# A change to a kernel

A Trainium2 kernel in Tile for eight cores. Each change is traced through the code before it is run; then its result is given, and at the end why.

## The inputs

From the reference program:

~~~python
D_MODEL = 1024
BATCH = 1
SEQ = 1024
DEPTH = 1
DEC_BATCH = 1
DEC_SEQ = 512
PAST_LEN = 128
N_ATT_HEADS = 4
ATT_QK_DIM = 64
ATT_V_DIM = 2 * ATT_QK_DIM
ATT_QK_WIDTH = N_ATT_HEADS * 2 * ATT_QK_DIM
ATT_WIDTH = N_ATT_HEADS * ATT_V_DIM
Q_BLOCK = 128
REL_BUCKETS = 32
REL_MAX_DIST = 128
SSM_D_INNER = D_MODEL
SSM_HEAD_DIM = 64
SSM_HEADS = SSM_D_INNER // SSM_HEAD_DIM
SSM_GROUPS = 2
SSM_HEADS_PER_GROUP = SSM_HEADS // SSM_GROUPS
SSM_STATE = 64
SSM_CONV = 3
SSM_CHUNK = 128
CONV_CH = SSM_D_INNER + 2 * SSM_GROUPS * SSM_STATE
IN_WIDTH = 2 * ATT_QK_WIDTH + ATT_WIDTH + SSM_D_INNER + CONV_CH + 2 * SSM_HEADS
N_EXPERTS = 16
CAPACITY_FACTOR = 2
EXPERT_FF = D_MODEL
PLE_DIM = 256
EPS = 1e-6
kernel_name = 'hybrid_diffattn_ssd_ec_encoder'
~~~

## The kernel

This version passes the check below. Parts that the changes do not touch are left out, as marked.

~~~python
import contextlib
import numpy as np
import ml_dtypes
import concourse.bass as bass
import concourse.tile as tile
from concourse import mybir
BF = mybir.dt.bfloat16
F16 = mybir.dt.float16
F32 = mybir.dt.float32
ALU = mybir.AluOpType
ACT = mybir.ActivationFunctionType
AX = mybir.AxisListType
EPS = 1e-6
# ... lines 14 to 26 left out
def _consts():
    i = np.arange(128)
    ident = np.eye(128)
# ... lines 30 to 42 left out
    oh1 = np.zeros((128, W1))
    for x in range(W1):
        oh1[_bucket(x - 1151), x] = 1
    oh2 = np.zeros((128, W2))
    for x in range(W2):
        oh2[_bucket(255 - x), x] = 1
    far_l = np.zeros((128, 128))
    far_r = np.zeros((128, 1536))
# ... lines 51 to 67 left out
    iota_r = np.tile(i[None, :], (128, 1))
    cb = np.concatenate([ident, gt, lt, le, ge, np.ones((128, 128)), iota_r, bmask, oh1, oh2, far_l, far_r], 1)
    q = np.arange(127)
    thr = np.concatenate([[0.0], 2.0 ** (-16 + q // 8) * (1 + (q % 8) / 8), [1.0]])
    wid = thr[1:] - thr[:-1]
    dlo = np.diff(np.concatenate([[0.0], thr[:-1]]))
    dwd = np.diff(np.concatenate([[0.0], wid]))
    cols = np.stack([i, i % 64, np.full(128, -0.5), thr[:-1], -thr[:-1], dlo, dwd, -i], 1).astype(float)
    fold = (i[:, None] % 64 == i[None, :] % 64) * 1.0
    cf = np.concatenate([ident, le, ge, np.ones((128, 128)), fold, cols], 1)
    return cb.astype(ml_dtypes.bfloat16), onehot.astype(np.float16), cf.astype(np.float32)
def kernel(tc, ins, outs):
    nc = tc.nc
    V, S, G, T, SY = nc.vector, nc.scalar, nc.gpsimd, nc.tensor, nc.sync
    RG = [list(range(8))]
# ... lines 83 to 86 left out
    pid = SY.partition_id()
    ds = bass.ds
# ... lines 89 to 93 left out
    def dbg(name, ap):
        if not DEBUG:
            return
        sh = list(ap.shape)
        d = nc.dram_tensor(name, sh, ap.dtype)
        SY.dma_start(out=d[tuple(slice(None) for _ in sh)], in_=ap)
        DBG.append(name)
# ... lines 101 to 104 left out
    def mm(name="mm", shape=(128, 512), dt=F32):
        return psum.tile(list(shape), dt, tag="mm", bufs=2, name=name)
    def sq(name="sq", shape=(128, 512), dt=F32):
        return psum.tile(list(shape), dt, tag="sq", bufs=2, name=name)
    def big(name="big", shape=(128, 1024), dt=F32):
        return psum.tile(list(shape), dt, tag="big", bufs=2, name=name)
    alt_n = [0]
    def alt(name="alt", shape=(128, 512), dt=F32):
        alt_n[0] += 1
        return (mm if alt_n[0] % 2 else sq)(name, shape, dt)
    own = es.enter_context(tc.sbuf_pool(name="own", bufs=1))
    cbt = cpool.tile([128, 896], BF, name="cbt")
    cft = cpool.tile([128, cfn.shape[1]], F32, name="cft")
    ident, tgt, tlt, tle, tge, ones_b, iota_r = [cbt[:, i * 128:(i + 1) * 128] for i in range(7)]
    mask2 = cbt[:, 384:640].rearrange("p (d i) -> p d i", d=2)
    ident_f, tle_f, tge_f, ones_f, fold_f = [cft[:, i * 128:(i + 1) * 128] for i in range(5)]
    dlw = cft[:, 645:647]
    iota_p, iota_64, mhalf, thr1, nthr1, dlo1, dwd1, niota = [cft[:, 640 + i:641 + i] for i in range(8)]
    def rsqrt(out, in_, scale, eps, n, parts=128, eng=None):
        (eng or V).tensor_scalar(out=out, in0=in_, scalar1=scale, scalar2=eps, op0=ALU.mult, op1=ALU.add)
        G.tensor_tensor(out=out, in0=out, in1=mhalf[0:parts, :].broadcast_to([parts, n]), op=ALU.pow)
    xo_p = own.tile([128, 1024], BF, name="xo_p")
    xo_s = own.tile([128, 512], BF, name="xo_s")
    po_p = own.tile([128, 256], BF, name="po_p")
    po_s = own.tile([64, 256], BF, name="po_s")
    affC = own.tile([128, 12, 2], F32, name="affC")
    osm = own.tile([128, 16], F32, name="osm")
    nlam = own.tile([128, 1], F32, name="nlam")
    gmf = own.tile([128, 8], F32, name="gmf")
    zer = own.tile([128, 24], BF, name="zer")
# ... lines 135 to 140 stand in the diff
    pO = esO.enter_context(tc.sbuf_pool(name="pO", bufs=1))
    SOy = pO.tile([128, 12, 128], F32, name="SOy")
    SOo = pO.tile([128, 12, 128], F32, name="SOo")
# ... lines 144 to 191 left out
    def load_x(i):
# ... lines 193 to 196 left out
        xt.append(x_)
    def load_w(dst, off, n):
        SY.dma_start(out=dst, in_=win[:, :, ds(off, n)], allow_slow_non_contiguous=True)
    SY.dma_start(out=cbt[:], in_=cbd[:, 0:896])
    load_x(0)
    SY.dma_start(out=gmix[:], in_=ins["g_mix"][0, :].rearrange("(k p) -> p k", p=128))
# ... lines 203 to 205 left out
    load_w(wrA[:, :, 128:256], pid * 128 + 2560, 128)
    load_x(2)
    SY.dma_start(out=cft[:], in_=cfd[:, :])
    load_x(3)
    load_w(wrB[:, :, 0:128], hd * 128 + 1024, 128)
    load_w(wrB[:, :, 128:130], pid * 2 + 3840, 2)
    load_w(wrB[:, :, 130:132], pid * 2 + 3856, 2)
    load_w(wrB[:, :, 132:260], pid * 128 + 1536, 128)
    load_w(wrB[:, :, 260:324], pid * 64, 64)
    load_w(wrB[:, :, 324:388], pid * 64 + 512, 64)
# ... lines 216 to 218 left out
    cvw = ins["conv_w"][0].rearrange("k c -> c k")
    SY.dma_start(out=cwx[:, 0:3], in_=cvw[ds(pid * 128, 128), :])
    SY.dma_start(out=cwx[0:64, 4:7], in_=cvw[ds(grp * 64 + 1024, 64), :])
    SY.dma_start(out=cwx[64:128, 4:7], in_=cvw[ds(grp * 64 + 1152, 64), :])
    SY.dma_start(out=cwx[:, 3:4], in_=ins["conv_b"][0, ds(pid * 128, 128)].unsqueeze(1))
    SY.dma_start(out=cwx[0:64, 7:8], in_=ins["conv_b"][0, ds(grp * 64 + 1024, 64)].unsqueeze(1))
    SY.dma_start(out=cwx[64:128, 7:8], in_=ins["conv_b"][0, ds(grp * 64 + 1152, 64)].unsqueeze(1))
    smb = own.tile([128, 16 + 256], BF, name="smb")
    SY.dma_start(out=smb[:, 0:4].rearrange("p (d h) -> p d h", d=2), in_=ins["dt_bias"][0, :, ds(pid * 2, 2)].partition_broadcast(128))
# ... lines 228 to 234 stand in the diff
    SY.dma_start(out=bgt[:], in_=ins["b_gate"][0, :].rearrange("(k p) -> p k", p=128))
    V.tensor_copy(out=gmf[:], in_=gmix[:])
    def wsplit(a, n, src):
# ... lines 238 to 249 left out
    def transposes(c):
        for t in range(c * 4, c * 4 + 4):
            x_ = xt[t // 2][:, t % 2, :]
            S.activation(out=sqj[:], in_=x_, func=ACT.Square, accum_out=ss[:, t:t + 1])
            ps = big("xtp", (128, 1024), BF)
            for k in range(8):
                T.transpose(ps[:, k * 128:(k + 1) * 128], x_[:, k * 128:(k + 1) * 128], ident)
            V.tensor_copy(out=xT[:, :, t * 128:(t + 1) * 128], in_=ps[:].rearrange("p (k t) -> p k t", k=8))
        sl = slice(c * 4, c * 4 + 4)
        rsqrt(rstd[:, sl], ss[:, sl], 1.0 / 1024, EPS, 4)
        ps = sq("rr")
        for t in range(4):
            T.transpose(ps[:, t * 128:(t + 1) * 128], rstd[:, c * 4 + t:c * 4 + t + 1].broadcast_to([128, 128]), ident_f)
        S.copy(rrow[:, c * 512:(c + 1) * 512], ps[:])
    def proj(c, o):
        cs = slice(c * 512, (c + 1) * 512)
        ps = mm("pj")
# ... lines 267 to 282 left out
    S.activation(out=xn_p[:], in_=xo_p[:], func=ACT.Square, accum_out=osm[:, 0:1])
    S.activation(out=xn_s[:], in_=xo_s[:], func=ACT.Square, accum_out=osm[:, 1:2])
    ps = mm("fo")
    T.matmul(ps[:, 0:1], lhsT=fold_f, rhs=osm[:, 1:2], start=True, stop=True)
    V.tensor_copy(out=osm[:, 1:2], in_=ps[:, 0:1])
# ... lines 288 to 291 left out
        ps = mm("uT")
# ... lines 293 to 296 left out
        V.scalar_tensor_tensor(out=uol[:, k, :], in0=ps[:, 0:192], scalar=gmf[:, k:k + 1], in1=uoh[:, k, :], op0=ALU.mult, op1=ALU.subtract)
    ps = big("xoT", (128, 2048), BF)
# ... lines 299 to 302 left out
    V.tensor_copy(out=xoT[:, :, 0:128], in_=ps[:, 0:1024].rearrange("p (k t) -> p k t", k=8))
    V.tensor_copy(out=xoT[:, :, 128:192].rearrange("p (j b) t -> p j b t", j=2), in_=ps[:, 1024:1536].rearrange("p (b j t) -> p j b t", b=4, j=2))
    tabc = own.tile([32, 1], BF, name="tabc")
    SY.dma_start(out=tabc[:], in_=ins["rel_bias"][:, ds(pid, 1)], allow_slow_non_contiguous=True)
    tab16 = own.tile([32, 1], BF, name="tab16")
    V.memset(tab16[:], 1.0)
    SY.dma_start(out=tab16[0:8, :], in_=ins["rel_bias"][31, ds(pid, 1)].partition_broadcast(8))
    SY.dma_start(out=tab16[8:16, :], in_=ins["rel_bias"][15, ds(pid, 1)].partition_broadcast(8))
    SY.dma_start(out=bmask[:], in_=cbd[:, 896:896 + 1536])
    SY.dma_start(out=QB[64:128, :], in_=ohd[64:128, :])
    tabr = own.tile([32, 128], BF, name="tabr")
    V.tensor_copy(out=tabr[:], in_=tabc[:].broadcast_to([32, 128]))
# ... lines 315 to 317 left out
        SY.dma_start(out=ot[0:32, 0, 0:896], in_=cbd[0:32, 896 + 1536 + j:896 + 1536 + j + 896])
        ps = sq("pt")
# ... lines 320 to 323 left out
        SY.dma_start(out=dd[:, j:j + 896], in_=ot[:, 1, 0:896])
    ddf = dd[:].rearrange("p w -> (p w)")
    sk1 = ddf[0:128 * 2687].rearrange("(p w) -> p w", w=2687)
    SY.dma_start(out=T1t[:], in_=sk1[:, 127:127 + 2048])
    SY.dma_start(out=T2t[:], in_=sk1[:, 2176 + 127:2176 + 127 + 384])
    flr = pX.tile([128, 2, 1024], BF, name="flr", tag="xt", bufs=4)
    flv = flr[0:32].rearrange("p a b -> p (a b)")
    SY.dma_start(out=flv[:, 0:1664], in_=cbd[0:32, 896 + 1536 + 2688:896 + 1536 + 2688 + 1664])
    fl = own.tile([32, 128], BF, name="fl")
    tab16f = own.tile([32, 1], F32, name="tab16f")
    V.tensor_copy(out=tab16f[:], in_=tab16[:])
    V.tensor_scalar_mul(fl[:], flv[:, 0:128], tab16f[:])
    for j in range(3):
        ps = sq("pt2")
        T.matmul(ps[:], lhsT=fl[0:17, :], rhs=flv[0:17, 128 + j * 512:640 + j * 512], start=True, stop=True)
        S.copy(KL[64:128, j * 512:(j + 1) * 512], ps[64:128, :])
    V.tensor_copy(out=id16[:], in_=ident)
    V.tensor_copy(out=tri16[:], in_=cbt[:, 128:384])
# ... lines 342 to 345 left out
    V.tensor_copy(out=smf[:, 0:10], in_=smb[:, 0:10])
    S.activation(out=smf[:, 4:8], in_=smf[:, 4:8], func=ACT.Exp)
# ... lines 348 to 350 left out
    V.tensor_tensor(out=lt_[:], in0=lp[:, 0:4:2, :], in1=lp[:, 1:4:2, :], op=ALU.mult)
    V.tensor_reduce(out=smf[:, 10:12], in_=lt_[:], axis=AX.X, op=ALU.add)
    S.activation(out=smf[:, 10:12], in_=smf[:, 10:12], func=ACT.Exp)
    V.tensor_scalar(out=nlam[:], in0=smf[:, 11:12], scalar1=0.2, scalar2=smf[:, 10:11], op0=ALU.subtract, op1=ALU.subtract)
# ... lines 355 to 360 left out
        V.scalar_tensor_tensor(out=acc[:], in0=pre[:, 0:1538], scalar=cw[:, wo:wo + 1], in1=acc[:], op0=ALU.mult, op1=ALU.add)
        V.scalar_tensor_tensor(out=acc[:], in0=pre[:, 2:1540], scalar=cw[:, wo + 2:wo + 3], in1=acc[:], op0=ALU.mult, op1=ALU.add)
        th = pX.tile([128, 1538], F32, name="th_" + nm, tag="cv", bufs=4)
        S.activation(out=th[:], in_=acc[:], func=ACT.Tanh)
        return acc, th
    acc, th = conv(pre_b, 4, "b")
    V.scalar_tensor_tensor(out=BT[:, 0:1538], in0=th[0:64, :], scalar=1.0, in1=acc[0:64, :], op0=ALU.add, op1=ALU.mult)
    V.scalar_tensor_tensor(out=CT2[64:128, 0:1538], in0=th[64:128, :], scalar=1.0, in1=acc[64:128, :], op0=ALU.add, op1=ALU.mult)
    G.tensor_copy(out=CT2[0:64, 0:1538], in_=CT2[64:128, 0:1538])
    xcT, th = conv(pre_x, 0, "x")
    V.scalar_tensor_tensor(out=xcT[:], in0=th[:], scalar=1.0, in1=xcT[:], op0=ALU.add, op1=ALU.mult)
# ... lines 372 to 374 left out
        ps = sq("xk")
# ... lines 376 to 378 left out
        ps = sq("bk", (128, 256), F16)
# ... lines 380 to 403 left out
    def smallvec(c0, nb):
        sl = slice(c0, c0 + nb)
        V.tensor_tensor(out=dtv[:, sl], in0=VZ[:, sl, 129:133], in1=bc(smf[:, 0:4], 1, nb), op=ALU.add)
        S.activation(out=dta[:, sl], in_=dtv[:, sl], func=ACT.Abs)
        S.activation(out=dta[:, sl], in_=dta[:, sl], func=ACT.Exp, scale=-1.0)
        S.activation(out=dta[:, sl], in_=dta[:, sl], func=ACT.Ln, bias=1.0)
        V.scalar_tensor_tensor(out=dtv[:, sl], in0=dtv[:, sl], scalar=0.0, in1=dta[:, sl], op0=ALU.max, op1=ALU.add)
        V.tensor_tensor(out=av[:, sl], in0=dtv[:, sl], in1=bc(smf[:, 4:8], 1, nb), op=ALU.mult)
        ps = sq("acu")
# ... lines 413 to 418 left out
        V.tensor_copy(out=acu[:, sl, 0:2], in_=ps[:, 64:64 + 2 * nb].rearrange("p (t c) -> p t c", c=2))
        V.tensor_copy(out=acu[:, sl, 2:4], in_=ps[:, 96:96 + 2 * nb].rearrange("p (t c) -> p t c", c=2))
        V.tensor_tensor(out=wsd[:, sl], in0=ps[:, 0:4 * nb].rearrange("p (t c) -> p t c", c=4), in1=acu[:, sl], op=ALU.subtract)
        S.activation(out=wsd[:, sl], in_=wsd[:, sl], func=ACT.Exp)
        S.activation(out=dect[:, sl], in_=ps[:, 128:128 + 2 * nb].rearrange("p (t c) -> p t c", c=2), func=ACT.Exp)
        S.activation(out=eac[:, sl], in_=acu[:, sl], func=ACT.Exp)
        V.tensor_tensor(out=wsd[:, sl], in0=wsd[:, sl], in1=dtv[:, sl], op=ALU.mult)
        for g in range(c0, c0 + nb, 4):
            gs = slice(g, g + 4)
# ... lines 428 to 437 left out
        S.activation(out=thz[:], in_=zsl, func=ACT.Tanh, scale=0.5)
        V.scalar_tensor_tensor(out=zsl, in0=thz[:], scalar=1.0, in1=zsl, op0=ALU.add, op1=ALU.mult)
# ... lines 440 to 466 left out
        S.activation(out=E_[:], in_=seg[:].rearrange("p (c h i) -> p c h i", c=2, h=2), func=ACT.Exp)
# ... lines 468 to 482 left out
        V.tensor_tensor(out=SOy[:, c0:c0 + 2, :], in0=yps[:, 0:256].rearrange("p (c f) -> p c f", c=2), in1=xdk[:, c0:c0 + 2, :], op=ALU.add)
# ... lines 484 to 489 left out
        V.tensor_tensor(out=t1[:], in0=ops[:].rearrange("p (a f) -> p a f", a=8), in1=bc(eac[:, c0:c0 + 2, :].rearrange("p c a -> p (c a)"), 2, 64), op=ALU.mult)
# ... lines 491 to 494 left out
        V.tensor_tensor(out=SOy[:, c0:c0 + 2, :], in0=t2[:], in1=VZ[:, c0:c0 + 2, 133:261], op=ALU.mult)
    def qkproj(c):
        ps, cs = proj(c, 516)
        qk = pX.tile([128, 512], F32, name="qk", tag="xt", bufs=4)
        V.tensor_tensor(out=qk[:], in0=ps[:], in1=rrow[:, cs], op=ALU.mult)
        S.mul(QB[0:64, cs], qk[0:64, :], 0.125)
        V.tensor_copy(out=QS[0:64, cs], in_=QB[0:64, cs])
# ... lines 502 to 515 left out
    w3b = esW.enter_context(tc.tile_pool(name="w3b", bufs=1, side="right", reuse_waits="tile"))
# ... lines 517 to 520 left out
    RYp = w3b.tile([128, 8, 128], F32, name="RYp")
    RYs = w3b.tile([64, 8, 128], F32, name="RYs")
    ROp = w3b.tile([128, 8, 128], F32, name="ROp")
# ... lines 524 to 527 left out
    wgd = ins["w_gate"][0].rearrange("(k p) c -> p k c", p=128)
# ... lines 529 to 533 left out
    SY.dma_start(out=gv[:, 0:1], in_=ins["g_subln"][0, :].unsqueeze(1))
    SY.dma_start(out=gv[:, 1:9], in_=ins["g_ssm_norm"][0, :].rearrange("(k p) -> p k", p=128))
    for i in GORD[0:3]:
        load_wg(i)
    SY.dma_start(out=wsu[:], in_=ins["w_ssm_up"][0].rearrange("(k p) c -> p k c", p=128))
# ... lines 539 to 550 left out
        ydiag(c)
    zbranch(8)
    for c in range(0, 12, 2):
# ... lines 554 to 560 stand in the diff
    def maxpass(q0, L, nm):
        nb = L // 128
        for qb in range(nb):
            ps = big("s1")
# ... lines 565 to 568 left out
            V.tensor_tensor_reduce(out=junk[:, 0:L], in0=ps[:, 0:L], in1=T1t[:, o_:o_ + L], scale=1.0, scalar=-3.0e38,
                                   op0=ALU.add, op1=ALU.max, accum_out=nm[:, 96 + qb:97 + qb])
        V.tensor_scalar_mul(nm[:, 96:96 + nb], nm[:, 96:96 + nb], -1.0)
        ps = sq("nmT")
        T.transpose(ps[:, 0:128], nm[:], ident_f)
# ... lines 574 to 576 left out
    def pass2(q0, L):
        nb = L // 128
        PT = []
        for kb in range(nb):
            ps = big("s2")
            near = (max(0, kb - 1) * 128, min(nb, kb + 2) * 128)
            for h in range(L // 512):
                a, b = h * 512, (h + 1) * 512
                na, nb_ = max(a, near[0]), min(b, near[1])
                ks = slice(q0 + kb * 128, q0 + (kb + 1) * 128)
                T.matmul(ps[:, a:b], lhsT=KS[:, ks], rhs=QS[:, q0 + a:q0 + b], start=True, stop=False)
                if na < nb_:
                    t0 = na - (kb - 1) * 128
                    T.matmul(ps[:, na:nb_], lhsT=ident, rhs=T2t[:, t0:t0 + nb_ - na], start=False, stop=False)
# ... lines 591 to 605 left out
    def gate(j):
# ... lines 607 to 611 left out
        S.activation(out=gT[:, j, :], in_=ps[:, 0:192], func=ACT.Tanh, scale=0.5, bias=bgf[:, j:j + 1])
# ... lines 613 to 619 left out
    dbg("d_SO", SOo[:])
    for (R_, n, c_) in ((RYp, 128, 0), (RYs, 64, 2)):
        S.activation(out=sqj[0:n, :].rearrange("p (a f) -> p a f", a=8), in_=R_[:], func=ACT.Square, accum_out=stt[0:n, c_:c_ + 1])
        rsqrt(stt[0:n, c_ + 1:c_ + 2], stt[0:n, c_:c_ + 1], 1.0 / 1024, 4 * EPS, 1, n)
        V.tensor_scalar_mul(R_[:], R_[:], stt[0:n, c_ + 1:c_ + 2])
    def transpose_split(srcp, srcs, dst, g_, psf):
        ps = psf("t3")
        T.transpose(ps[:, 0:128], srcp, ident_f)
        T.transpose(ps[:, 128:192], srcs, ident_f[0:64, 0:64])
        S.mul(dst[0], ps[:, 0:192], g_)
        V.scalar_tensor_tensor(out=dst[1], in0=ps[:, 0:192], scalar=g_, in1=dst[0], op0=ALU.mult, op1=ALU.subtract)
    for k in range(8):
        transpose_split(RYp[:, k, :], RYs[:, k, :], (smT[0][:, k, :], smT[1][:, k, :]), gvf[:, 1 + k:2 + k], sq)
    def ssmup(j):
        js = slice(j * 128, (j + 1) * 128)
        pss = sq("pss")
        for k in range(8):
            T.matmul(pss[:, 0:192], lhsT=wsu[:, k, js], rhs=smT[0][:, k, :], start=(k == 0), stop=False)
            T.matmul(pss[:, 0:192], lhsT=wsu[:, k, js], rhs=smT[1][:, k, :], start=False, stop=(k == 7))
        V.scalar_tensor_tensor(out=m2[:, j, :], in0=gT[:, 8 + j, :], scalar=1.0, in1=pss[:, 0:192], op0=ALU.add, op1=ALU.mult)
    for j in range(8):
# ... lines 641 to 655 stand in the diff
    def load_exp(pool, e, i, after=None):
        w_ = pool.tile([128, 8, 1024], BF, name=f"we{e}{i}", tag=f"we{e}{i}", bufs=1)
        if after is not None:
            V.tensor_copy(out=w_[0:1, 0, 0:1], in_=after)
        SY.dma_start(out=w_[:], in_=ins[WSRC[i]][0, e].rearrange("(k p) c -> p k c", p=128))
# ... lines 661 to 663 left out
    p3 = es3.enter_context(tc.sbuf_pool(name="p3", bufs=1, reuse_waits="tile"))
    wau = p3.tile([128, 4, 1024], BF, name="wau")
    SY.dma_start(out=wau[:], in_=ins["w_att_up"][0].rearrange("(k p) c -> p k c", p=128))
# ... lines 667 to 675 stand in the diff
    wrf = p3.tile([128, 8, 16], F32, name="wrf")
    SY.dma_start(out=wrt[:], in_=ins["w_router"][0].rearrange("(k p) e -> p k e", p=128))
    gff = p3.tile([128, 8], BF, name="gff")
    SY.dma_start(out=gff[:], in_=ins["g_ffn"][0, :].rearrange("(k p) -> p k", p=128))
# ... lines 680 to 686 stand in the diff
    V.tensor_tensor(out=wrf[:], in0=wrt[:], in1=bc(gfff[:], 2, 16), op=ALU.mult)
    atT = [p3.tile([128, 4, 192], BF, name="ath"), p3.tile([128, 4, 192], F16, name="atl")]
    for (R_, n, c_) in ((ROp, 128, 4), (ROs, 64, 12)):
        Rv = R_[:].rearrange("p (a m) f -> p a m f", m=2)
        D = p3.tile([n, 4, 128], F32, name=f"D{n}")
        Q = p3.tile([n, 4, 128], BF, name=f"Q{n}")
        G.tensor_scalar(out=D[:], in0=Rv[:, :, 1, :], scalar1=nlam[0:n, :], scalar2=None, op0=ALU.mult)
        G.tensor_tensor(out=D[:], in0=D[:], in1=Rv[:, :, 0, :], op=ALU.add)
        for hh in range(4):
            S.activation(out=Q[:, hh, :], in_=D[:, hh, :], func=ACT.Square, accum_out=stt[0:n, c_ + hh:c_ + hh + 1])
        rsqrt(stt[0:n, c_ + 4:c_ + 8], stt[0:n, c_:c_ + 4], 1.0 / 128, EPS, 4, n, G)
# ... lines 698 to 702 left out
    for k in range(4):
        transpose_split(Dp[:, k, :], Ds_[:, k, :], (atT[0][:, k, :], atT[1][:, k, :]), gvf[:, 0:1], mm)
    mT = [p3.tile([128, 8, 192], BF, name="mh"), p3.tile([128, 8, 192], F16, name="ml")]
    for j in range(8):
        js = slice(j * 128, (j + 1) * 128)
        psa = mm("psa")
# ... lines 709 to 711 left out
        m1 = p3.tile([128, 192], F32, name="m1", bufs=2)
        V.scalar_tensor_tensor(out=m1[:], in0=gT[:, j, :], scalar=1.0, in1=psa[:, 0:192], op0=ALU.add, op1=ALU.mult)
        V.tensor_tensor(out=m1[:], in0=m1[:], in1=m2[:, j, :], op=ALU.add)
        S.copy(mT[0][:, j, :], m1[:])
        V.tensor_tensor(out=mT[1][:, j, :], in0=m1[:], in1=mT[0][:, j, :], op=ALU.subtract)
    hacc = [big("hA"), big("hB")]
    hT = p3.tile([128, 8, 192], F32, name="hT")
# ... lines 719 to 724 left out
    for c in range(4):
        T.matmul(hbank(c), lhsT=ident, rhs=xoT[:, 2 * c:2 * c + 2, :].rearrange("p k t -> p (k t)"), start=True, stop=False)
# ... lines 727 to 729 left out
    lgp, ssp = mm("lgp"), sq("ssp")
    lgs, sss = mm("lgs"), sq("sss")
    for c in range(4):
# ... lines 733 to 735 left out
        T.matmul(hbank(c), lhsT=ones_b[0:1, :], rhs=zer[0:1, 0:1].broadcast_to([1, 384]), start=False, stop=True)
        bk = hbank(c).rearrange("p (k t) -> p k t", k=2)
        V.tensor_copy(out=hT[:, 2 * c:2 * c + 2, :], in_=bk)
        sqT = p3.tile([128, 2, 192], F32, name="sqT", bufs=2)
        S.activation(out=sqT[:], in_=bk, func=ACT.Square)
        for k in (2 * c, 2 * c + 1):
            st_, sp_ = k == 0, k == 7
# ... lines 743 to 752 stand in the diff
        lg = p3.tile([n, 16], F32, name=f"lg{n}")
        mx = p3.tile([n, 4], F32, name=f"mx{n}")
        af = p3.tile([n, 16], F32, name=f"af{n}")
        V.tensor_reduce(out=mx[:, 0:1], in_=ps[0:n, 0:16], axis=AX.X, op=ALU.max)
        V.tensor_scalar(out=lg[:], in0=ps[0:n, 0:16], scalar1=mx[:, 0:1], scalar2=None, op0=ALU.subtract)
        S.activation(out=lg[:], in_=lg[:], func=ACT.Exp, scale=osm[0:n, rc:rc + 1], accum_out=mx[:, 1:2])
# ... lines 759 to 788 stand in the diff
    es3.close()
    esW.close()
    p4 = es.enter_context(tc.sbuf_pool(name="p4", bufs=1, reuse_waits="tile"))
    for (e, i) in ((1, 0), (1, 1), (0, 2), (1, 2)):
        load_exp(p4, e, i, affC[0:1, 0, 0:1])
    PTp = [p4.tile([128, 1024], BF, name=f"PTp{e}") for e in range(2)]
    PTs = p4.tile([128, 512], BF, name="PTs")
    xs = p4.tile([128, 2, 8, 192], BF, name="xs")
    hm = p4.tile([128, 2, 8, 192], BF, name="hm")
    ye = [p4.tile([128, 1024], BF, name=f"ye{e}") for e in range(2)]
    yes = p4.tile([128, 1024], BF, name="yes")
# ... lines 800 to 818 left out
    V.tensor_scalar_mul(naff[:], affC[:], -1.0)
# ... lines 820 to 834 left out
    def rank(e):
        s_ = p4a.tile([128, 32], F32, name=f"sch{e}")
        cnt, thr, lo, hi, m_, tm = [s_[:, 2 * i:2 * i + 2] for i in range(6)]
# ... lines 838 to 905 left out
    def ffn(e):
        for f in range(8):
            ps = alt("gu")
            fs = slice(f * 128, (f + 1) * 128)
# ... lines 910 to 913 left out
            S.activation(out=tg[:], in_=ps[:, 0:192], func=ACT.Tanh, scale=0.5)
# ... lines 915 to 923 left out
    V.tensor_scalar_mul(affH[:], affC[:], 0.5)
# ... lines 925 to 929 left out
    for e in range(2):
        for c in range(2):
            ps = big("ptp", (128, 512), BF)
            for t in range(4):
                T.transpose(ps[:, t * 128:(t + 1) * 128], Pg[:, c * 4 + t, e * 128:(e + 1) * 128], ident)
            S.copy(PTp[e][:, c * 512:(c + 1) * 512], ps[:])
    ps = big("ptp", (128, 512), BF)
    for t in range(4):
        T.transpose(ps[:, t * 128:(t + 1) * 128], Pgs[:, t, :], ident)
    S.copy(PTs[:], ps[:])
    es4.close()
# ... lines 941 to 951 stand in the diff
    SY.dma_start(out=wpg[:], in_=ins["w_ple_gate"][0].rearrange("(k p) c -> p k c", p=128))
# ... lines 953 to 969 stand in the diff
        for f in range(8):
            T.matmul(pa[0:64, :], lhsT=hm[:, 0, f, 128:192], rhs=we[0][2][:, f, jsl], start=(f == 0), stop=(f == 7))
            T.matmul(pb_[64:128, :], lhsT=hm[:, 1, f, 128:192], rhs=we[1][2][:, f, jsl], start=(f == 0), stop=(f == 7))
        V.tensor_copy(out=yes[0:64, jsl], in_=pa[0:64, :])
        S.copy(yes[64:128, jsl], pb_[64:128, :])
    def down_p(j):
        jsl = slice(j * 512, (j + 1) * 512)
        for e in range(2):
            ps = alt("ye")
# ... lines 979 to 1112 stand in the diff
~~~

## The check

Each version is built for the chip and then run in the instruction-level simulator with its race detector on. The run must end, and the outputs must be finite and agree with the reference within bounds. A version can fail by a data race, a semaphore race, a deadlock, NaN or inf, wrong values, a read of memory that it has not written, or a refusal by the build. The simulator fills memory that was never written with NaN and refuses most reads of bytes that still belong to an earlier tile. Tile gives a tile its slot at its first write; tiles of one tag take their slots in the order in which the code first writes them, while other ready work may be reordered; a deadlock over slots is found when the kernel is built.

## Change 1, to the kernel above

~~~diff
--- before.py
+++ after.py
@@ -135,6 +135,8 @@
     V.memset(zer[:], 0.0)
     bgt = own.tile([128, 16], BF, name="bgt")
     bgf = own.tile([128, 16], F32, name="bgf")
+    xprm = ins["x_prompt"].rearrange("a (t q) d -> a t q d", t=8)
+    pprm = ins["p_prompt"].rearrange("z a (t q) d -> z a t q d", t=8)
     xsamp = ins["x_sample"].rearrange("a (t q) d -> a t q d", t=4)
     psamp = ins["p_sample"].rearrange("z a (t q) d -> z a t q d", t=4)
     esO = contextlib.ExitStack()
@@ -228,7 +230,8 @@
     SY.dma_start(out=smb[:, 4:8].rearrange("p (d h) -> p d h", d=2), in_=ins["a_log"][0, :, ds(pid * 2, 2)].partition_broadcast(128))
     SY.dma_start(out=smb[:, 8:10], in_=ins["d_skip"][0, ds(pid * 2, 2)].partition_broadcast(128))
     SY.dma_start(out=smb[:, 16:272], in_=ins["lam_params"][0].rearrange("a b -> (a b)").partition_broadcast(128))
-    SY.dma_start(out=xo_p[:], in_=ins["x_prompt"][0, ds(pid * 128, 128), :])
+    for t in range(8):
+        SY.dma_start(out=xo_p[t * 16:(t + 1) * 16, :], in_=xprm[0, t, ds(pid * 16, 16), :])
     for t in range(4):
         for j in range(2):
             SY.dma_start(out=xo_s[j * 64 + t * 16:j * 64 + (t + 1) * 16, :], in_=xsamp[0, t, ds(pid * 16, 16), j * 512:(j + 1) * 512])
@@ -554,7 +557,7 @@
         yout(c)
     with tc.collective(replica_groups=RG, shared_outs=[RYp[:], RYs[:]], sems=1) as cc:
         (r0,) = cc.sems
-        n = cc.remote_dma_broadcast_einops(RYp[:], SOy[:, 0:8, :], remote_sem=r0, rearrange="R p S f -> S p R f")
+        n = cc.remote_dma_broadcast_einops(RYp[:], SOy[:, 0:8, :], remote_sem=r0, rearrange="R (S i) t f -> S (t i) R f", sizes={"S": 8})
         n += cc.remote_dma_broadcast_einops(RYs[:], SOy[:, 8:12, :], remote_sem=r0, rearrange="R (S i) t f -> S (t i) R f", sizes={"S": 8})
         cc.wait_inc(r0, n, acquire=[RYp[:], RYs[:]])
     junk = sqj
@@ -641,15 +644,15 @@
         ssmup(j)
     with tc.collective(replica_groups=RG, shared_outs=[ROp[:], ROs[:]], sems=1) as cc:
         (r0,) = cc.sems
-        n = cc.remote_dma_broadcast_einops(ROp[:], SOo[:, 0:8, :], remote_sem=r0, rearrange="R p S f -> S p R f")
+        n = cc.remote_dma_broadcast_einops(ROp[:], SOo[:, 0:8, :], remote_sem=r0, rearrange="R (S i) t f -> S (t i) R f", sizes={"S": 8})
         n += cc.remote_dma_broadcast_einops(ROs[:], SOo[:, 8:12, :], remote_sem=r0, rearrange="R (S i) t f -> S (t i) R f", sizes={"S": 8})
         cc.wait_inc(r0, n, acquire=[ROp[:], ROs[:]])
     esS.close()
     es2.close()
     esO.close()
     hp = es.enter_context(tc.sbuf_pool(name="hp", bufs=1, reuse_waits="tile"))
-    h_p = hp.tile([128, 1024], F32, name="h_p")
-    h_s = hp.tile([128, 512], F32, name="h_s")
+    hg = [hp.tile([128, 512], F32, name=f"h{g}") for g in range(3)]
+    GC = [slice(64 * g, 64 * g + 64) for g in range(3)]
     U2 = hp.tile([128, 12, 1024], BF, name="U2")
     we = [[None] * 3, [None] * 3]
     WSRC = ("w_exp_gate", "w_exp_up", "w_exp_down")
@@ -667,9 +670,7 @@
     wou = p3.tile([128, 8, 1024], BF, name="wou")
     V.tensor_copy(out=wou[0:1, 0, 0:1], in_=ROp[0:1, 0, 0:1])
     SY.dma_start(out=wou[:], in_=ins["w_out"][0].rearrange("(k p) c -> p k c", p=128))
-    rowp = p3.tile([128, 1024], BF, name="rowp")
     rows_ = p3.tile([128, 512], BF, name="rows")
-    SY.dma_start(out=rowp[:], in_=ins["g_ffn"][0, :].partition_broadcast(128))
     for j in range(2):
         SY.dma_start(out=rows_[j * 64:(j + 1) * 64, :], in_=ins["g_ffn"][0, j * 512:(j + 1) * 512].partition_broadcast(64))
     wrt = p3.tile([128, 8, 16], BF, name="wrt")
@@ -680,7 +681,8 @@
     gfff = p3.tile([128, 8], F32, name="gfff")
     load_exp(pe0, 0, 0, ROp[0:1, 0, 0:1])
     load_exp(pe0, 0, 1, ROp[0:1, 0, 0:1])
-    SY.dma_start(out=po_p[:], in_=ins["p_prompt"][0, 0, ds(pid * 128, 128), :])
+    for t in range(8):
+        SY.dma_start(out=po_p[t * 16:(t + 1) * 16, :], in_=pprm[0, 0, t, ds(pid * 16, 16), :])
     for t in range(4):
         SY.dma_start(out=po_s[t * 16:(t + 1) * 16, :], in_=psamp[0, 0, t, ds(pid * 16, 16), :])
     V.tensor_copy(out=gfff[:], in_=gff[:])
@@ -743,10 +745,10 @@
             T.matmul(lgp[:, 0:16], lhsT=hT[:, k, 0:128], rhs=wrf[:, k, :], start=st_, stop=sp_)
             T.matmul(lgs[0:64, 0:16], lhsT=hT[:, k, 128:192], rhs=wrf[:, k, :], start=st_, stop=sp_)
             T.matmul(ssp[:, 0:1], lhsT=sqT[:, k % 2, 0:128], rhs=ones_f[:, 0:1], start=st_, stop=sp_)
-            for j in range(2):
-                T.matmul(sss[j * 64:(j + 1) * 64, 0:1], lhsT=sqT[:, k % 2, 128:192], rhs=ones_f[:, 0:1], start=st_, stop=sp_)
+            T.matmul(sss[0:64, 0:1], lhsT=sqT[:, k % 2, 128:192], rhs=ones_f[:, 0:1], start=st_, stop=sp_)
     V.tensor_scalar(out=osm[:, 6:7], in0=ssp[:, 0:1], scalar1=1.0 / 1024, scalar2=EPS, op0=ALU.mult, op1=ALU.add)
-    V.tensor_scalar(out=osm[:, 7:8], in0=sss[:, 0:1], scalar1=1.0 / 1024, scalar2=EPS, op0=ALU.mult, op1=ALU.add)
+    V.memset(osm[64:128, 7:8], 1.0)
+    V.tensor_scalar(out=osm[0:64, 7:8], in0=sss[0:64, 0:1], scalar1=1.0 / 1024, scalar2=EPS, op0=ALU.mult, op1=ALU.add)
     G.tensor_tensor(out=osm[:, 6:8], in0=osm[:, 6:8], in1=mhalf.broadcast_to([128, 2]), op=ALU.pow)
     affs = []
     for (n, ps, rc) in ((128, lgp, 6), (64, lgs, 7)):
@@ -759,30 +761,31 @@
         V.reciprocal(mx[:, 2:3], mx[:, 1:2])
         V.tensor_scalar_mul(af[:], lg[:], mx[:, 2:3])
         affs.append(af)
-    u2b_p = p3.tile([128, 1024], BF, name="u2b_p")
-    u2b_s = p3.tile([128, 512], BF, name="u2b_s")
-    pp = big("hpt")
-    for k in range(8):
-        T.transpose(pp[:, k * 128:(k + 1) * 128], hT[:, k, 0:128], ident_f)
-    V.scalar_tensor_tensor(out=u2b_p[:], in0=pp[:], scalar=osm[:, 6:7], in1=rowp[:], op0=ALU.mult, op1=ALU.mult)
-    S.copy(h_p[:], pp[:])
-    pq = big("hst")
-    for j in range(2):
-        jj = slice(j * 64, (j + 1) * 64)
-        for b in range(4):
-            T.transpose(pq[jj, j * 512 + b * 128:j * 512 + (b + 1) * 128], hT[:, j * 4 + b, 128:192], ident_f)
-        V.scalar_tensor_tensor(out=u2b_s[jj, :], in0=pq[jj, j * 512:(j + 1) * 512], scalar=osm[jj, 7:8], in1=rows_[jj, :], op0=ALU.mult, op1=ALU.mult)
-        S.copy(h_s[jj, :], pq[jj, j * 512:(j + 1) * 512])
-    dbg("d_hp", h_p[:])
+    ps = mm("rfold")
+    for g, (pp_, c) in enumerate(((slice(0, 64), 6), (slice(64, 128), 6), (slice(0, 64), 7))):
+        T.matmul(ps[:, g:g + 1], lhsT=fold_f[pp_, :], rhs=osm[pp_, c:c + 1], start=True, stop=True)
+    V.tensor_copy(out=osm[:, 8:11], in_=ps[:, 0:3])
+    u2b = []
+    for g in range(3):
+        ps = sq("hpt")
+        for j in range(2):
+            for b in range(4):
+                T.transpose(ps[j * 64:(j + 1) * 64, b * 128:(b + 1) * 128], hT[:, j * 4 + b, GC[g]], ident_f)
+        u_ = p3.tile([128, 512], BF, name=f"u2b{g}")
+        V.scalar_tensor_tensor(out=u_[:], in0=ps[:], scalar=osm[:, 8 + g:9 + g], in1=rows_[:], op0=ALU.mult, op1=ALU.mult)
+        S.copy(hg[g][:], ps[:])
+        u2b.append(u_)
     dbg("d_aff", affs[0][:])
     with tc.collective(replica_groups=RG, shared_outs=[affC[:], U2[:]], sems=2) as cc:
         ra, ru = cc.sems
-        n = cc.remote_dma_broadcast_einops(affC[:, 0:8, :], affs[0][:], remote_sem=ra, rearrange="R p (S e) -> S p R e")
+        n = cc.remote_dma_broadcast_einops(affC[:, 0:8, :], affs[0][:], remote_sem=ra, rearrange="R (t i) (S e) -> S (R i) t e", sizes={"i": 16})
         n += cc.remote_dma_broadcast_einops(affC[:, 8:12, :], affs[1][:], remote_sem=ra, rearrange="R (t i) (S e) -> S (R i) t e", sizes={"i": 16})
         cc.wait_inc(ra, n, acquire=[affC[:]])
-        n = cc.remote_dma_broadcast_einops(U2[:, 0:8, :], u2b_p[:], remote_sem=ru, repeat="R p f -> S p R f")
-        for j in range(2):
-            n += cc.remote_dma_broadcast_einops(U2[:, 8:12, j * 512:(j + 1) * 512], u2b_s[j * 64:(j + 1) * 64, :], remote_sem=ru, repeat="R (t i) f -> S (R i) t f", sizes={"i": 16})
+        n = 0
+        for g in range(3):
+            for j in range(2):
+                n += cc.remote_dma_broadcast_einops(U2[:, 4 * g:4 * g + 4, j * 512:(j + 1) * 512], u2b[g][j * 64:(j + 1) * 64, :], remote_sem=ru,
+                                                    repeat="R (t i) f -> S (R i) t f", sizes={"i": 16})
         cc.wait_inc(ru, n, acquire=[U2[:]])
     dbg("d_affC", affC[:])
     dbg("d_U2s", U2[:, 8:12, :])
@@ -941,11 +944,9 @@
     p5 = es.enter_context(tc.sbuf_pool(name="p5", bufs=1, reuse_waits="tile"))
     wpp = p5.tile([128, 2, 1024], BF, name="wpp")
     bpl = p5.tile([1, 1024], BF, name="bpl")
-    gfp = p5.tile([128, 1024], BF, name="gfp")
     gfs = p5.tile([128, 512], BF, name="gfs")
     SY.dma_start(out=wpp[:], in_=ins["w_ple_proj"][0].rearrange("(k p) c -> p k c", p=128))
     SY.dma_start(out=bpl[:], in_=ins["b_ple_gate"][0:1, :])
-    SY.dma_start(out=gfp[:], in_=ins["g_final"][:].partition_broadcast(128))
     for j in range(2):
         SY.dma_start(out=gfs[j * 64:(j + 1) * 64, :], in_=ins["g_final"][j * 512:(j + 1) * 512].partition_broadcast(64))
     wpg = pe0.tile([128, 8, 1024], BF, name="wpg", tag="we00", bufs=1)
@@ -953,17 +954,17 @@
     pT = p5.tile([128, 2, 192], BF, name="pT")
     ffn(1)
     late = pe0.tile([128, 4096], F32, name="late", tag="we01", bufs=1)
-    pj_p, pj_s, tgp, tgs = late[:, 0:1024], late[:, 1024:1536], late[:, 1536:2560], late[:, 2560:3072]
-    RP = U2[:, 0:8, :]
-    RS = U2[:, 8:12, :].rearrange("p t f -> p (t f)").rearrange("p (r f) -> p r f", r=8)
-    incs = []
-    h2T = p5.tile([128, 8, 192], BF, name="h2T")
+    pjg = [late[:, g * 512:(g + 1) * 512] for g in range(3)]
+    tgg = [late[:, 1536 + g * 512:2048 + g * 512] for g in range(3)]
+    RR = [U2[:, 4 * g:4 * g + 4, :].rearrange("p t f -> p (t f)").rearrange("p (r f) -> p r f", r=8) for g in range(3)]
     OG = p4.tile([128, 8, 1024], BF, name="OG", tag="we10", bufs=1)
     OSP = p4.tile([128, 8, 1024], BF, name="OSP", tag="we11", bufs=1)
-    OS, PBs = OSP[:, 0:4, :], OSP[:, 4:8, :]
+    OO = [OG[:, 0:4, :], OG[:, 4:8, :], OSP[:, 0:4, :]]
+    PB = [p5.tile([128, 4, 1024], BF, name="PBa")[:], p5.tile([128, 4, 1024], BF, name="PBb")[:], OSP[:, 4:8, :]]
     f5 = p5.tile([128, 16], F32, name="f5")
-    ob_p = p5.tile([128, 1024], BF, name="ob_p")
-    ob_s = p5.tile([128, 512], BF, name="ob_s")
+    h2T = p5.tile([128, 8, 192], BF, name="h2T")
+    gacc = [None] * 3
+    inc_c, inc_o = [0] * 3, [0] * 3
     def down_s(j):
         jsl = slice(j * 512, (j + 1) * 512)
         pa, pb_ = alt("ys0"), alt("ys1")
@@ -979,134 +980,88 @@
             for f in range(8):
                 T.matmul(ps[:], lhsT=hm[:, e, f, 0:128], rhs=we[e][2][:, f, jsl], start=(f == 0), stop=(f == 7))
             (V.tensor_copy if e == 0 else S.copy)(ye[e][:, jsl], ps[:])
-    def combine_s():
-        n = 0
+    def combine(g, j):
+        jj, jsl = slice(j * 64, (j + 1) * 64), slice(j * 512, (j + 1) * 512)
+        for t in range(4):
+            ps = alt("pb")
+            if g == 2:
+                T.matmul(ps[:], lhsT=PTs[:, t * 128:(t + 1) * 128], rhs=yes[:, jsl], start=True, stop=True)
+            else:
+                for e in range(2):
+                    T.matmul(ps[:], lhsT=PTp[e][:, (4 * g + t) * 128:(4 * g + t + 1) * 128], rhs=ye[e][:, jsl], start=(e == 0), stop=(e == 1))
+            (V.tensor_copy if t % 2 == 0 else S.copy)(PB[g][:, t, jsl], ps[:])
+        inc_c[g] += cc.remote_dma_broadcast_einops(RR[g][jj, :, :], PB[g][:, :, jsl], remote_sem=cc.sems[g],
+                                                   rearrange="R (S i) t f -> S (t i) R f", sizes={"S": 8})
+    def consume(g):
+        gacc[g] = big("gacc")
         for j in range(2):
-            jj, jsl = slice(j * 64, (j + 1) * 64), slice(j * 512, (j + 1) * 512)
-            for t in range(4):
-                ps = alt("pb")
-                T.matmul(ps[:], lhsT=PTs[:, t * 128:(t + 1) * 128], rhs=yes[:, jsl], start=True, stop=True)
-                (V.tensor_copy if t % 2 == 0 else S.copy)(PBs[:, t, jsl], ps[:])
-            n += cc.remote_dma_broadcast_einops(RS[jj, :, :], PBs[:, :, jsl], remote_sem=cc.sems[4],
-                                                rearrange="R (S i) t f -> S (t i) R f", sizes={"S": 8})
-        incs_s.append(n)
-    def combine_p(q):
-        qsl = slice(q * 256, (q + 1) * 256)
-        PB = p5.tile([128, 8, 256], BF, name=f"PB{q}", tag="PB", bufs=2)
-        for t in range(0, 8, 2):
-            ps = alt("pb")
-            for i in range(2):
-                for e in range(2):
-                    T.matmul(ps[:, i * 256:(i + 1) * 256], lhsT=PTp[e][:, (t + i) * 128:(t + i + 1) * 128], rhs=ye[e][:, qsl], start=(e == 0), stop=(e == 1))
-            (V.tensor_copy if t % 4 == 0 else S.copy)(PB[:, t:t + 2, :], ps[:].rearrange("p (t f) -> p t f", t=2))
-        incs.append(cc.remote_dma_broadcast_einops(RP[:, :, qsl], PB[:], remote_sem=cc.sems[q], rearrange="R p S f -> S p R f"))
-    def consume_s():
-        cc.wait_inc(cc.sems[4], incs_s[0], acquire=[RS])
-        pr = alt("sums")
+            T.matmul(gacc[g][j * 64:(j + 1) * 64, j * 512:(j + 1) * 512], lhsT=ones_b[0:1, 0:64], rhs=bpl[:, j * 512:(j + 1) * 512], start=True, stop=False)
+        cc.wait_inc(cc.sems[g], inc_c[g], acquire=[RR[g]])
+        pr = alt("sum")
         for r in range(8):
-            T.matmul(pr[:], lhsT=ident, rhs=RS[:, r, :], start=(r == 0), stop=(r == 7))
-        hb = p5.tile([128, 512], BF, name="hbs")
-        V.tensor_tensor(out=hb[:], in0=h_s[:], in1=pr[:], op=ALU.add)
-        V.tensor_tensor(out=h_s[:], in0=h_s[:], in1=pr[:], op=ALU.add)
-        ps = alt("h2s", (128, 512), BF)
+            T.matmul(pr[:], lhsT=ident, rhs=RR[g][:, r, :], start=(r == 0), stop=(r == 7))
+        hb = p5.tile([128, 512], BF, name="hb", bufs=2)
+        V.tensor_tensor(out=hb[:], in0=hg[g][:], in1=pr[:], op=ALU.add)
+        V.tensor_tensor(out=hg[g][:], in0=hg[g][:], in1=pr[:], op=ALU.add)
+        ps = alt("h2", (128, 512), BF)
         for b in range(4):
             T.transpose(ps[:, b * 128:(b + 1) * 128], hb[:, b * 128:(b + 1) * 128], ident)
-        S.copy(h2T[:, :, 128:192].rearrange("p (j b) t -> p j b t", j=2), ps[:].rearrange("p (b j t) -> p j b t", b=4, j=2))
+        S.copy(h2T[:, :, GC[g]].rearrange("p (j b) t -> p j b t", j=2), ps[:].rearrange("p (b j t) -> p j b t", b=4, j=2))
         for k in range(8):
             for j in range(2):
-                T.matmul(gs[j * 64:(j + 1) * 64, j * 512:(j + 1) * 512], lhsT=h2T[:, k, 128:192], rhs=wpg[:, k, j * 512:(j + 1) * 512], start=False, stop=(k == 7))
-    def finish_s():
+                T.matmul(gacc[g][j * 64:(j + 1) * 64, j * 512:(j + 1) * 512], lhsT=h2T[:, k, GC[g]], rhs=wpg[:, k, j * 512:(j + 1) * 512], start=False, stop=(k == 7))
+    def finish(g):
+        tg_ = tgg[g]
+        f_ = [f5[:, 4 * g + i:4 * g + i + 1] for i in range(3)]
         for j in range(2):
             jj = slice(j * 64, (j + 1) * 64)
-            S.activation(out=tgs[jj, :], in_=gs[jj, j * 512:(j + 1) * 512], func=ACT.Tanh, scale=0.5)
-        V.scalar_tensor_tensor(out=tgs, in0=tgs, scalar=1.0, in1=pj_s, op0=ALU.add, op1=ALU.mult)
-        V.tensor_tensor(out=h_s[:], in0=h_s[:], in1=tgs, op=ALU.add)
-        S.activation(out=tgs, in_=h_s[:], func=ACT.Square, accum_out=f5[:, 0:1])
+            S.activation(out=tg_[jj, :], in_=gacc[g][jj, j * 512:(j + 1) * 512], func=ACT.Tanh, scale=0.5)
+        V.scalar_tensor_tensor(out=tg_, in0=tg_, scalar=1.0, in1=pjg[g], op0=ALU.add, op1=ALU.mult)
+        V.tensor_tensor(out=hg[g][:], in0=hg[g][:], in1=tg_, op=ALU.add)
+        S.activation(out=tg_, in_=hg[g][:], func=ACT.Square, accum_out=f_[0])
         ps = alt("ff")
-        T.matmul(ps[:, 0:1], lhsT=fold_f, rhs=f5[:, 0:1], start=True, stop=True)
-        V.tensor_copy(out=f5[:, 1:2], in_=ps[:, 0:1])
-        rsqrt(f5[:, 2:3], f5[:, 1:2], 1.0 / 1024, EPS, 1)
-        V.scalar_tensor_tensor(out=ob_s[:], in0=h_s[:], scalar=f5[:, 2:3], in1=gfs[:], op0=ALU.mult, op1=ALU.mult)
-        n = 0
+        T.matmul(ps[:, 0:1], lhsT=fold_f, rhs=f_[0], start=True, stop=True)
+        rsqrt(f_[2], ps[:, 0:1], 1.0 / 1024, EPS, 1)
+        ob = p5.tile([128, 512], BF, name="ob", bufs=2)
+        V.scalar_tensor_tensor(out=ob[:], in0=hg[g][:], scalar=f_[2], in1=gfs[:], op0=ALU.mult, op1=ALU.mult)
         for j in range(2):
-            n += cc.remote_dma_broadcast_einops(OS[:, :, j * 512:(j + 1) * 512], ob_s[j * 64:(j + 1) * 64, :], remote_sem=cc.sems[5], repeat="R (t i) f -> S (R i) t f", sizes={"i": 16})
-        incs_s.append(n)
-    def store_s():
-        cc.wait_inc(cc.sems[5], incs_s[1], acquire=[OS])
-        SY.dma_start(out=outs[1][0].rearrange("(t q) f -> q t f", q=128), in_=OS)
-    def consume_p(q):
-        qsl = slice(q * 256, (q + 1) * 256)
-        cc.wait_inc(cc.sems[q], incs[q], acquire=[RP[:, :, qsl]])
-        pr = alt("sum")
-        for r in range(8):
-            T.matmul(pr[:, 0:256], lhsT=ident, rhs=RP[:, r, qsl], start=(r == 0), stop=(r == 7))
-        hb = p5.tile([128, 256], BF, name="hb", bufs=2)
-        V.tensor_tensor(out=hb[:], in0=h_p[:, qsl], in1=pr[:, 0:256], op=ALU.add)
-        V.tensor_tensor(out=h_p[:, qsl], in0=h_p[:, qsl], in1=pr[:, 0:256], op=ALU.add)
-        ps = alt("h2p", (128, 256), BF)
-        for i in range(2):
-            T.transpose(ps[:, i * 128:(i + 1) * 128], hb[:, i * 128:(i + 1) * 128], ident)
-        S.copy(h2T[:, 2 * q:2 * q + 2, 0:128], ps[:].rearrange("p (k t) -> p k t", k=2))
-        for k in (2 * q, 2 * q + 1):
-            for j in range(2):
-                T.matmul(gp[:, j * 512:(j + 1) * 512], lhsT=h2T[:, k, 0:128], rhs=wpg[:, k, j * 512:(j + 1) * 512], start=False, stop=(k == 7))
-    def finish_p():
-        for j in range(2):
-            jsl = slice(j * 512, (j + 1) * 512)
-            S.activation(out=tgp[:, jsl], in_=gp[:, jsl], func=ACT.Tanh, scale=0.5)
-            V.scalar_tensor_tensor(out=tgp[:, jsl], in0=tgp[:, jsl], scalar=1.0, in1=pj_p[:, jsl], op0=ALU.add, op1=ALU.mult)
-            V.tensor_tensor(out=h_p[:, jsl], in0=h_p[:, jsl], in1=tgp[:, jsl], op=ALU.add)
-            S.activation(out=tgp[:, jsl], in_=h_p[:, jsl], func=ACT.Square, accum_out=f5[:, 4 + j:5 + j])
-        V.tensor_tensor(out=f5[:, 6:7], in0=f5[:, 4:5], in1=f5[:, 5:6], op=ALU.add)
-        rsqrt(f5[:, 7:8], f5[:, 6:7], 1.0 / 1024, EPS, 1)
-        ns = []
-        for j in range(2):
-            jsl = slice(j * 512, (j + 1) * 512)
-            V.scalar_tensor_tensor(out=ob_p[:, jsl], in0=h_p[:, jsl], scalar=f5[:, 7:8], in1=gfp[:, jsl], op0=ALU.mult, op1=ALU.mult)
-            ns.append(cc.remote_dma_broadcast_einops(OG[:, :, jsl], ob_p[:, jsl], remote_sem=cc.sems[6 + j], repeat="R p f -> S p R f"))
-        for j in range(2):
-            jsl = slice(j * 512, (j + 1) * 512)
-            cc.wait_inc(cc.sems[6 + j], ns[j], acquire=[OG[:, :, jsl]])
-            (SY, S)[j].dma_start(out=outs[0][0].rearrange("(r p) f -> p r f", p=128)[:, :, jsl], in_=OG[:, :, jsl])
-    incs_s = []
+            inc_o[g] += cc.remote_dma_broadcast_einops(OO[g][:, :, j * 512:(j + 1) * 512], ob[j * 64:(j + 1) * 64, :], remote_sem=cc.sems[3 + g],
+                                                       repeat="R (t i) f -> S (R i) t f", sizes={"i": 16})
+    def store(g):
+        cc.wait_inc(cc.sems[3 + g], inc_o[g], acquire=[OO[g]])
+        dst = outs[1][0] if g == 2 else outs[0][0, g * 512:(g + 1) * 512, :]
+        SY.dma_start(out=dst.rearrange("(t q) f -> q t f", q=128), in_=OO[g])
     ps = big("pTp", (128, 1024), BF)
     for k in range(2):
         T.transpose(ps[:, k * 512:k * 512 + 128], po_p[:, k * 128:(k + 1) * 128], ident)
         T.transpose(ps[:, k * 512 + 128:k * 512 + 192], po_s[:, k * 128:(k + 1) * 128], ident[0:64, 0:64])
     V.tensor_copy(out=pT[:], in_=ps[:].rearrange("p (k c) -> p k c", k=2)[:, :, 0:192])
-    ps = big("pj")
-    for k in range(2):
+    for g in range(3):
+        ps = big("pj")
+        for k in range(2):
+            for j in range(2):
+                T.matmul(ps[j * 64:(j + 1) * 64, j * 512:(j + 1) * 512], lhsT=pT[:, k, GC[g]], rhs=wpp[:, k, j * 512:(j + 1) * 512], start=(k == 0), stop=(k == 1))
         for j in range(2):
-            T.matmul(ps[:, j * 512:(j + 1) * 512], lhsT=pT[:, k, 0:128], rhs=wpp[:, k, j * 512:(j + 1) * 512], start=(k == 0), stop=(k == 1))
-    S.mul(pj_p, ps[:], 0.5)
-    ps = big("pjs")
-    for k in range(2):
-        for j in range(2):
-            T.matmul(ps[j * 64:(j + 1) * 64, j * 512:(j + 1) * 512], lhsT=pT[:, k, 128:192], rhs=wpp[:, k, j * 512:(j + 1) * 512], start=(k == 0), stop=(k == 1))
-    for j in range(2):
-        jj = slice(j * 64, (j + 1) * 64)
-        S.mul(pj_s[jj, :], ps[jj, j * 512:(j + 1) * 512], 0.5)
-    gp, gs = big("gp"), big("gs")
-    for j in range(2):
-        T.matmul(gp[:, j * 512:(j + 1) * 512], lhsT=ones_b[0:1, :], rhs=bpl[:, j * 512:(j + 1) * 512], start=True, stop=False)
-    for j in range(2):
-        T.matmul(gs[j * 64:(j + 1) * 64, j * 512:(j + 1) * 512], lhsT=ones_b[0:1, 0:64], rhs=bpl[:, j * 512:(j + 1) * 512], start=True, stop=False)
-    with tc.collective(replica_groups=RG, shared_outs=[U2[:], OG[:], OS], sems=8) as cc:
+            jj = slice(j * 64, (j + 1) * 64)
+            S.mul(pjg[g][jj, :], ps[jj, j * 512:(j + 1) * 512], 0.5)
+    with tc.collective(replica_groups=RG, shared_outs=[U2[:], OG[:], OO[2]], sems=6) as cc:
         down_s(0)
+        combine(2, 0)
         down_s(1)
-        combine_s()
+        combine(2, 1)
         down_p(0)
-        combine_p(0)
-        consume_s()
-        combine_p(1)
-        finish_s()
+        consume(2)
         down_p(1)
-        consume_p(0)
-        combine_p(2)
-        consume_p(1)
-        combine_p(3)
-        store_s()
-        consume_p(2)
-        consume_p(3)
-        finish_p()
+        finish(2)
+        combine(0, 0)
+        combine(0, 1)
+        combine(1, 0)
+        combine(1, 1)
+        consume(0)
+        store(2)
+        finish(0)
+        consume(1)
+        store(0)
+        finish(1)
+        store(1)
     es.close()
~~~

### Trace

1. Hunks in order.
 - `xprm`, `pprm`: views of prompt inputs as (t q), t=8.
 - `xo_p`: eight 16-partition loads replace one.
 - `RYp`, `ROp`: the first broadcast's rearrange becomes "R (S i) t f -> S (t i) R f".
 - `h_p`, `h_s` become `hg[0..2]`; `GC` gives token slices.
 - `rowp` goes; `po_p` is loaded in eight pieces.
 - `sss` shrinks to partitions 0:64; `osm[64:128, 7:8]` gets a memset.
 - `rfold` (tag mm) fills `osm[:, 8:11]`; `hpt` (tag sq) and `u2b[g]` replace `pp`, `pq`, `u2b_p`, `u2b_s`.
 - `affC`, `U2` broadcasts change pattern.
 - `gfp` goes; `pjg`, `tgg`, `RR`, `OO`, `PB`, `gacc` appear; tail is rewritten per group with six semaphores.

2. Do all users of prompt ownership agree? With `pid`=R, local partition t*16+i holds token t*128+R*16+i. `SOy[:, 0:8, :]` holds token t*128+p at [p, t]. Splitting p as (S i) sends i=0..15 of every t to core S, partition (t i): t=0 gives 0..15, t=3 gives 48..63, t=7 gives 112..127, the order of `xo_p` and `po_p`. `ROp` uses the same pattern. The destination is [128, 8, 128], R in the middle, so every partition is written.

3. Does `affC` keep its meaning? `affs[0]` is [128, 16], split as (t i) and (S e), S=8, e=2. It lands at partition R*16+i, block t: token t*128+R*16+i. Before, it landed at partition p, block R: token R*128+p. Both say [p, block] is token block*128+p, so rank and gather see the same layout.

4. `U2`: for g=0, `u2b[0][0:64]` holds t=0..3 and features 0..511; it goes to `U2[:, 0:4, 0:512]`. g=1, j=1 goes to `U2[:, 4:8, 512:1024]`; g=2 covers 8:12. Six sends tile 12 x 1024 exactly. `n = 0` restarts the count after the `ra` wait, and `ru` is waited on once for all six.

5. `hpt`: `hT[:, j * 4 + b, GC[g]]` is [128, 64]; its transpose is [64, 128] at partitions j*64. j=0,b=0 writes cols 0:128; j=1,b=3 writes partitions 64:128, cols 384:512. Feature index is j*512+b*128, matching `rows_`. All bytes of one 2 KiB bank are written before V and S read; the reads are Tile-ordered.

6. Is `osm` column 7 initialised above 64? `V.memset(osm[64:128, 7:8], 1.0)` writes it before G's `pow` over `osm[:, 6:8]`; the lower half comes from `sss[0:64]`. The g=2 fold reads only 0:64. `fold_f[64 + i, m]` is 1 where m%64 = i, so g=1 copies partitions 64..127 into both halves. The values are right.

7. Do the `rfold` matmuls clash? g=0 and g=2 contract rows 0..63, g=1 rows 64..127; all write columns of one bank over four quadrants. Three `start=True` clear bits only, and each group is one matmul, so data survive. The Trainium skill's PSUM page does warn that TensorE writes from different row tiles into one bank and quadrant can collide, with wrong sums at 1-2 columns, so queue order is not an answer on the chip. All three go to one PSUM tile. Whether the simulator models concurrent row tiles is not shown by the printed lines. The lines of `yout` that would show whether half-row operands already share the `ops` bank are left out. This stays open.

8. PSUM tags around it. `lgp`, `lgs` hold both mm slots; their readers, `tensor_reduce` and `tensor_scalar`, precede `rfold` in the code and need nothing from it. `ssp`, `sss` are read before `hpt`. No slot cycle.

9. Tail slots. `big` has two: `pTp`, three `pj`, then `gacc[2]`, `gacc[0]`, `gacc[1]`. `gacc[1]` needs `gacc[2]` freed; its reader is the Tanh of `finish(2)`, before `consume(0)`. `alt` tiles are copied out at once; `down_s` holds one mm and one sq. No cycle.

10. Semaphores. `combine(2, 0)` and `(2, 1)` add into `inc_c[2]`; `consume(2)` waits for the sum on `sems[2]`. `combine(0, 0)` to `(1, 1)` all stand before `consume(0)`. Outputs use `sems[3 + g]`: 3, 4, 5, within six. Each semaphore has one wait on its full total, so no partial arrival meets it.

11. Combine layout. g=1, t=3 uses `PTp[e][:, 896:1024]`, the last block. `RR[g]` views four 1024-wide blocks as eight 512 rows; j=0 fills partitions 0:64 with features 0:512, j=1 the rest. `consume` sums r=0..7 into [128, 512], the layout of `hg[g]`. The "(b j t)" copy puts feature block j*4+b into `h2T[:, :, GC[g]]`.

12. `gacc` bias starts with `ones_b[0:1, 0:64]`, at partitions j*64, bank j; later matmuls use `start=False`, k=7 stops. Only that quadrant pair's bits are cleared, and the two halves sit in different banks.

13. Finish. `rsqrt(f_[2], ps[:, 0:1], ...)` reads PSUM on V; G touches only `f5` and `mhalf`, so GpSimd has no PSUM operand. Columns 4g..4g+2 end at 10 of 16. `tgg[2]` ends at 3072 of 4096.

14. Buffers. `ob` and `hb` have two slots; the third use, g=1, waits for g=2's readers, which Tile releases track, sends included as for the old `PB` with `bufs=2`. `OO[0]`, `OO[1]`, `OO[2]` and `PB[2]` are disjoint slices of `OG` and `OSP`. `store` writes rows g*512 onward for g=0 and g=1, and `outs[1][0]` for g=2, as (t q), matching R*16+i.

15. Space. `hp` stays at 6 KiB plus `U2`. p3 falls by 2 KiB. p5: PB 8 to 16, `hb`s 2 to 2, outputs 3 to 2, `gfp` -2: net +5 KiB. Visible tail: hp 30, pe0 32, p4 87, p5 about 31, about 180 KiB, plus `own` and left-out tiles against about 208. The exact total cannot be formed, but room appears to remain.

16. Weighing: indices, counts and slots close. The riskiest new access is `rfold`'s row halves in one bank, which no printed line fully closes; then the p5 growth. Neither is certain on printed evidence, and the numbers agree everywhere, so a pass is forecast, with a bank conflict as the likeliest alternative.

Verdict before the run: it passes the check (chance of passing: 64 in 100).

### Result

The version failed with a data race.

~~~text
concourse.bass_interp.WorkerRaceCondition: Worker process crashed during simulation: 1 (exit code 1), 2 (exit code 1), 3 (exit code 1), 4 (exit code 1), 5 (exit code 1), 6 (exit code 1), 7 (exit code 1), 8 (exit code 1)
Worker 1 raised bass_rust.PsumBankConflict: PSUM bank conflict (core 0): PE WRITE(rfold_2628) and the earlier PE WRITE(rfold_2628) both use PSUM bank 6, partitions 0-31, and nothing orders them: the earlier instruction is PE instruction #2656 and engine PE is only synchronized with PE instructions through #2653. PSUM collision: two Tensor Engine matmuls from different row tiles (stationary operands at SBUF partitions 0 and 64, tiling mode 64x128) write the same PSUM bank quadrant (partitions 0-127 and 0-127) without ordering. The PE array runs different row tiles of one tiling mode concurrentl [cut]
Prior Instruction I-2629 :  PE Matmult wait:S[Pool_88]>=69 out=[dt.float32@rfold_2628_set:[[512, 128], [1, 1]]] in=[dt.float32@osm_114_set+6:[[16, 64], [1, 1]], dt.float32@cft_108_set+512:[[648, 64], [1, 128]]] start_tensor_calc=True stop_tensor_calc=True tile_size=(64, 128) tile_position=(0, 0)  layer=timed_kernel
Current Instruction I-2630 :  PE Matmult out=[dt.float32@rfold_2628_set+1:[[512, 128], [1, 1]]] in=[dt.float32@osm_114_set+1030:[[16, 64], [1, 1]], dt.float32@cft_108_set+41984:[[648, 64], [1, 128]]] start_tensor_calc=True stop_tensor_calc=True tile_size=(64, 128) tile_position=(64, 0)  layer=timed_kernel
Prior Instruction Traceback:
File "kernel.py", line 766, in kernel
T.matmul(ps[:, g:g + 1], lhsT=fold_f[pp_, :], rhs=osm[pp_, c:c + 1], start=True, stop=True)
~~~

## Why change 1 failed

Another version passed the same check. Against the failing version (the hunks that bear on the fault; 3 others are left out):

~~~diff
--- before.py
+++ after.py
@@ -72,7 +72,7 @@
     wid = thr[1:] - thr[:-1]
     dlo = np.diff(np.concatenate([[0.0], thr[:-1]]))
     dwd = np.diff(np.concatenate([[0.0], wid]))
-    cols = np.stack([i, i % 64, np.full(128, -0.5), thr[:-1], -thr[:-1], dlo, dwd, -i], 1).astype(float)
+    cols = np.stack([i, i % 64, np.full(128, -0.5), thr[:-1], -thr[:-1], dlo, dwd, -i, i < 64, i >= 64], 1).astype(float)
     fold = (i[:, None] % 64 == i[None, :] % 64) * 1.0
     cf = np.concatenate([ident, le, ge, np.ones((128, 128)), fold, cols], 1)
     return cb.astype(ml_dtypes.bfloat16), onehot.astype(np.float16), cf.astype(np.float32)
@@ -118,7 +118,7 @@
     ident, tgt, tlt, tle, tge, ones_b, iota_r = [cbt[:, i * 128:(i + 1) * 128] for i in range(7)]
     mask2 = cbt[:, 384:640].rearrange("p (d i) -> p d i", d=2)
     ident_f, tle_f, tge_f, ones_f, fold_f = [cft[:, i * 128:(i + 1) * 128] for i in range(5)]
-    dlw = cft[:, 645:647]
+    half2 = cft[:, 648:650]
     iota_p, iota_64, mhalf, thr1, nthr1, dlo1, dwd1, niota = [cft[:, 640 + i:641 + i] for i in range(8)]
     def rsqrt(out, in_, scale, eps, n, parts=128, eng=None):
         (eng or V).tensor_scalar(out=out, in0=in_, scalar1=scale, scalar2=eps, op0=ALU.mult, op1=ALU.add)
@@ -762,8 +762,9 @@
         V.tensor_scalar_mul(af[:], lg[:], mx[:, 2:3])
         affs.append(af)
     ps = mm("rfold")
-    for g, (pp_, c) in enumerate(((slice(0, 64), 6), (slice(64, 128), 6), (slice(0, 64), 7))):
-        T.matmul(ps[:, g:g + 1], lhsT=fold_f[pp_, :], rhs=osm[pp_, c:c + 1], start=True, stop=True)
+    V.tensor_scalar_mul(osm[:, 11:13], half2, osm[:, 6:7])
+    V.tensor_scalar_mul(osm[:, 13:14], half2[:, 0:1], osm[:, 7:8])
+    T.matmul(ps[:, 0:3], lhsT=fold_f, rhs=osm[:, 11:14], start=True, stop=True)
     V.tensor_copy(out=osm[:, 8:11], in_=ps[:, 0:3])
     u2b = []
     for g in range(3):
~~~

The loop `for g, (pp_, c) in enumerate(((slice(0, 64), 6), (slice(64, 128), 6), (slice(0, 64), 7))):` issues three matmuls into one PSUM tile, `ps = mm("rfold")`. For g=0 the operands `fold_f[pp_, :]` and `osm[pp_, c:c + 1]` start at SBUF partition 0; for g=1 they start at 64. Each contracts 64 rows, so the message lists `tile_size=(64, 128)` with `tile_position=(0, 0)` for I-2629 and `(64, 0)` for I-2630. Both write all 128 partitions of bank 6, and nothing orders them.

The deciding rule is in the message and in the Trainium skill's PSUM page: different row tiles of one tiling mode may not write one bank and quadrant at once. Separate columns do not help. Tile gives two TensorE instructions queue order only.

The repair masks on the Vector engine, `V.tensor_scalar_mul(osm[:, 11:13], half2, osm[:, 6:7])` and its neighbour, then issues one 128-row matmul, `T.matmul(ps[:, 0:3], lhsT=fold_f, rhs=osm[:, 11:14], start=True, stop=True)`, fed by the added mask columns. With a single matmul the conflict is gone, not just silenced.

A chip is at risk too: that page measures error 1004 from four fp32 columns per matmul and silently wrong sums at one or two. These matmuls write one column each. This kernel on a chip: not run.

The trace in hindsight. Step 7 failed at the decision, not the search. It named `rfold`, quoted the row halves, cited the warning on row tiles, and then left it open because "Whether the simulator models concurrent row tiles is not shown by the printed lines". Step 16 turned that into a pass. The cited rule already decided it: operands start at partitions 0 and 64, the output spans `ps[:, g:g + 1]` on 128 partitions of one tile, and no instruction of another engine stands between the matmuls. The appeal to left-out lines of `yout` was beside the point.

Step 14 let the two-slot `ob` close on tracked releases; the run does not test that, because it stopped at `rfold`, before the tail.

Step 15's p5 sum holds: PB grows from 8 to 16 KiB, `hb` with `hbs` goes from 2 to 2, `ob` from 3 to 2, `gfp` takes off 2, so +5 KiB is right as net. The exact total stayed unformed, but the version was built and reached the simulator, so space was not the fault.

To carry over. When a change issues matmuls whose operands are 64-row halves at partitions 0 and 64, check whether two of them write the same PSUM bank and quadrant with only TensorE queue order between them; disjoint output columns do not make that safe.
